# A change to a kernel

A Trainium2 kernel in raw Bass. Each change is traced through the code before it is run; then its result is given, and at the end why.

## The inputs

From the reference program:

~~~python
D_MODEL = 1024
BATCH = 1
SEQ = 512
DEPTH = 2
CHUNK = 64
Q_BLOCK = 128
N_A_LAYERS = DEPTH // 2
N_B_LAYERS = DEPTH - N_A_LAYERS
HEAD_DIM = 64
FOX_HEADS = D_MODEL // HEAD_DIM
DIFF_HEADS = D_MODEL // (2 * HEAD_DIM)
DIFF_V_DIM = 2 * HEAD_DIM
D_FF = 2816
CONV_WIDTH = 3
ROPE_THETA = 10000.0
LN_EPS = 1e-5
RMS_EPS = 1e-5
DN_ALPHA = (2 * DEPTH) ** 0.25
DN_BETA = (8 * DEPTH) ** -0.25
DEPTH_2 = 1
GRID_W = 64
N_Q_HEADS = 8
N_KV_HEADS = 2
Q_PER_KV = N_Q_HEADS // N_KV_HEADS
ATTN_WIDTH = N_Q_HEADS * HEAD_DIM
KV_WIDTH = N_KV_HEADS * HEAD_DIM
AXIAL_DIM = HEAD_DIM // 2
SSD_D_INNER = D_MODEL
SSD_HEADDIM = 64
SSD_HEADS = SSD_D_INNER // SSD_HEADDIM
SSD_GROUPS = 2
SSD_HEADS_PER_GROUP = SSD_HEADS // SSD_GROUPS
SSD_STATE = 128
CONV_K = 5
CHUNK_2 = 128
CONV_CH = SSD_D_INNER + 2 * SSD_GROUPS * SSD_STATE
N_BRANCH = 2
D_FF_2 = ((8 * D_MODEL // 3 + 255) // 256) * 256
EPS = 1e-6
D_IN_PROJ = sum(IN_SPLITS)
_drawn_inputs = setup_inputs
def setup_inputs(seed=0):
    out = dict(first_inputs(seed))
    for name, value in second_inputs(seed + 1).items():
        if name != "x":
            out[name + "_2"] = value
    return out
def setup_inputs(seed=0):
    import zlib
    import numpy as np
    out = dict(_drawn_inputs(seed))
    spreads = {}
    factors = {'b_subln_g': 7.14,
     'ffn_conv_b': 3.825,
     'q_norm_2': 8.0,
     'k_norm_2': 8.0,
     'conv_b_2': 3.475}
    for name, (base, spread) in spreads.items():
        noise = np.random.default_rng([zlib.crc32(name.encode()), seed]).standard_normal(out[name].shape)
        drawn = base * np.exp(spread * noise) if base else spread * noise
        out[name] = __import__('jax').numpy.asarray(drawn.astype(out[name].dtype))
    for name, factor in factors.items():
        out[name] = (out[name] * factor).astype(out[name].dtype)
    return out
~~~

## The kernel

This version passes the check below. Parts that the changes do not touch are left out, as marked.

~~~python
import math
import numpy as np
import concourse.bass as bass
from concourse import mybir
F32 = mybir.dt.float32
F32R = mybir.dt.float32r
BF16 = mybir.dt.bfloat16
ALU = mybir.AluOpType
ACT = mybir.ActivationFunctionType
AX = mybir.AxisListType.X
S = 512
D = 1024
KT = 8
FF = 22
ALPHA = 4.0 ** 0.25
LAM_INIT = 0.8 - 0.6 * math.exp(-0.3)
NEG = -1.0e30
LAGS = (0, 2, 3, 5)
RATES = (1.0, 0.6, 1.1, 0.3)
FIRST = 16640
def rng(a, b):
    return list(range(a, b))
def halves(h):
    return [64 * h + 2 * d + e for e in range(2) for d in range(32)]
def turned(h):
    return [64 * h + x for x in rng(0, 16) + rng(32, 48) + rng(16, 32) + rng(48, 64)]
# ... lines 27 to 70 left out
def unit_places():
    at, out = 0, {}
    for key, parts in unit_table().items():
        kt, n = parts[0][2], sum(len(p[3]) for p in parts)
        out[key] = (at, kt, n)
        at += 128 * kt * n
    return out, at
# ... lines 78 to 96 left out
    mean = np.full((128, 128), 1.0 / D, np.float32)
    blk = np.kron(np.eye(2), np.full((64, 64), 1.0 / 64)).astype(np.float32)
# ... lines 99 to 115 left out
class Queue:
    def __init__(self, sem, chained, eng):
        self.sem, self.n, self.chained, self.eng, self.seen = sem, 0, chained, eng, {}
    def op(self, fn, *after, inc=True, chain=True):
        if self.eng is not None:
            waits = list(flat(after))
            if self.chained and chain and self.n:
                waits.append((self.sem, self.n))
            need = {}
            for sem, v in waits:
                if v > self.seen.get(sem.name, 0) and v > need.get(sem.name, (None, 0))[1]:
                    need[sem.name] = (sem, v)
            for name, (sem, v) in need.items():
                self.eng.wait_ge(sem, v)
                self.seen[name] = v
            ins = fn(self.eng)
            if inc:
                ins.then_inc(self.sem, 1)
        if inc:
            self.n += 1
        return (self.sem, self.n)
    def last(self):
        return (self.sem, self.n) if self.n else None
def flat(x):
    for y in x:
        if y is None:
            continue
        if isinstance(y, list) or (isinstance(y, tuple) and y and (y[0] is None or isinstance(y[0], (list, tuple)))):
            yield from flat(y)
        elif isinstance(y, tuple) and len(y) == 2:
            yield y
def program(nc, xT, wall, small, cfp, cmask, outT, order, mem, turn, engine):
    places, _ = unit_places()
# ... lines 149 to 151 left out
    if True:
        def sem(name):
            if name not in mem:
                mem[name] = nc.alloc_semaphore(name=name)
            return mem[name]
# ... lines 157 to 162 left out
        PE, AC, DV, PO, SP = (Queue(q, c, engine if turn == n else None) for q, c, n in (
            (s_pe, False, "pe"), (s_act, True, "act"), (s_dve, True, "dve"), (s_pool, True, "pool"), (None, False, "sp")))
        def sp(fn, *after):
            SP.op(fn, *after, inc=False)
        def at(name, n, dt, off, parts=128):
            if name not in mem:
                mem[name] = nc.alloc_sbuf_tensor_at(name, [parts, n], dt, offset=FIRST + off)
            return mem[name]
        K = 1024
        base = 0
        FP = at("FP", 3200, F32, base)
        MK = at("MK", 1408, BF16, base + 12800)
        MKF = at("MKF", 1408, F32, 100 * K)
        SM = at("SM", nsm, F32, base + 15616)
        base = 15616 + nsm * 4
        base = (base + 63) // 64 * 64
        TN = at("TN", 128, F32, base)
        base += 512
        LAMT = at("LAMT", 64, F32, base)
        base += 256
        NEGC = at("NEGC", 64, F32, base)
        base += 256
        RAW = [at(f"RAW{i}", 2048, F32, base + 8 * K * i) for i in range(2)]
        base += 16 * K
        HI = [at(f"HI{i}", 2048, F32R, base + 8 * K * i) for i in range(2)]
        base += 16 * K
        LO = [at(f"LO{i}", 2048, F32R, base + 8 * K * i) for i in range(2)]
        base += 16 * K
        XH = at("XH", 4096, F32R, base)
        YH = at("YH", 4096, F32, base)
        base += 16 * K
        XL = at("XL", 4096, F32R, base)
        YL = at("YL", 4096, F32, base)
# ... lines 196 to 198 left out
        if "PS" not in mem:
            mem["PS"] = [nc.alloc_psum_tensor(f"PS{i}", [128, 512], F32) for i in range(8)]
        PS = mem["PS"]
        IDN, UPP, LOW, MEAN, BLK, ONE = (FP[:, 128 * i:128 * i + 128] for i in range(6))
        ONE512 = FP[:, 640:1152]
        COSA, SINA, COSB, SINB = (FP[:, 1152 + 512 * i:1664 + 512 * i] for i in range(4))
        IDB, CAUS, CHNK = (MK[:, 128 * i:128 * i + 128] for i in range(3))
        MF, MB = MK[:, 384:896], MK[:, 896:1408]
        def col(name, j=0, n=1):
            a = sm[name][0]
            return SM[:, a + j:a + j + n]
        def blk(t, j, w=512):
            return t[:, w * j:w * j + w]
        free = [None] * 8
        def marks():
            return [PE.last(), AC.last(), DV.last(), PO.last()]
        xtok = [None] * 8
        def split(src, h, l, *after):
            a = AC.op(lambda e: e.activation(h, src, ACT.Copy), *after)
            d = DV.op(lambda e: e.tensor_tensor(l, src, h.bitcast(F32), ALU.subtract), a)
            return d
        XF = at("XF", 4096, F32, 120 * K)
        sp(lambda e: e.dma_start(XF[:, 0:1024], xT[:, 0:1024]).then_inc(s_xa, 16))
        sp(lambda e: e.dma_start(XF[:, 1024:4096], xT[:, 1024:4096]).then_inc(s_x, 16))
        sp(lambda e: e.dma_start(SM[:, :], small).then_inc(s_in, 16))
        sp(lambda e: e.dma_start(FP[:, :], cfp).then_inc(s_in, 16))
        sp(lambda e: e.dma_start(MKF[:, :], cmask).then_inc(s_in, 16))
        INP = (s_in, 48)
        for j in range(8):
            xtok[j] = split(blk(XF, j), blk(XH, j), blk(XL, j), (s_xa, 16) if j < 2 else (s_x, 16))
        DV.op(lambda e: e.tensor_copy(MK[:, :], MKF[:, :]), INP)
        DV.op(lambda e: e.memset(NEGC[:, 0:1], 1e-5))
        DV.op(lambda e: e.memset(NEGC[:, 1:2], 1e-6))
        CONST = DV.op(lambda e: e.memset(NEGC[:, 2:3], 1.0))
        EPS5, EPS6 = NEGC[:, 0:1], NEGC[:, 1:2]
# ... lines 234 to 236 left out
        def load_raw(i):
            key = order[i]
            off, kt, n = places[key]
            r = RAW[i % 2]
            src = wall[off:off + 128 * kt * n].rearrange("(p n) -> p n", p=128)
            sp(lambda e: e.dma_start(r[:, 0:kt * n], src).then_inc(s_raw[i % 2], 16), raw_free[i % 2])
        def split_steps(i):
            off, kt, n = places[order[i]]
# ... lines 245 to 266 left out
        def part_step(n):
            if parts_due[0] is not None:
                parts_due[1] += n
                if parts_due[1] >= 2.5:
                    parts_due[1] -= 2.5
                    next(parts_due[0], None)
        def take(key):
# ... lines 274 to 287 left out
            def release(t):
                part_free[i % 2] = t
            return HI[i % 2], LO[i % 2], kt, n, (lambda k: made[i][k // 2]), release
        def mm(out, a, b, start, stop, *after, inc=False):
            return PE.op(lambda e: e.matmul(out, a, b, start=start, stop=stop), *after, inc=inc)
        def tr(out, src, ident, *after, inc=False):
            return PE.op(lambda e: e.transpose(out, src, ident), *after, inc=inc)
        lin_bank = [0, [0, 1, 2, 3, 4, 7]]
        def pick():
            b = lin_bank[1][lin_bank[0] % len(lin_bank[1])]
            lin_bank[0] += 1
            return b
        beside = [None, 0.0, 0.0]
        def alongside(gen, rate):
            beside[0], beside[1], beside[2] = gen, rate, 0.0
        def tick(n=1.0):
            part_step(n)
            if beside[0] is not None:
                beside[2] += n * beside[1]
                while beside[2] >= 1.0:
                    beside[2] -= 1.0
                    next(beside[0], None)
        def until(cond):
            while not cond():
                next(beside[0])
        def drain():
            if beside[0] is not None:
                for _ in beside[0]:
                    pass
            beside[0] = None
        def lin_fm(keys, xh, xl, xt, widths=(128, 128), together=False):
            banks = [pick() for _ in widths]
            parts = [take(key) for key in keys]
            total = sum(p[2] for p in parts)
            toks = [None] * len(widths)
            at_k = []
            for p, (hi, lo, kt, n, ready, release) in enumerate(parts):
                at_k += [(p, k) for k in range(kt)]
            def step(j, kk):
                p, k = at_k[kk]
                hi, lo, kt, n, ready, release = parts[p]
                c, w, b = sum(widths[:j]), widths[j], banks[j]
                wh, wl = hi[:, k * n + c:k * n + c + w], lo[:, k * n + c:k * n + c + w]
                o = PS[b][0:w, :]
                mm(o, wh, xh(kk), kk == 0, False, ready(k), xt(kk), free[b] if kk == 0 else None)
                mm(o, wh, xl(kk), False, False)
                toks[j] = mm(o, wl, xh(kk), False, kk == total - 1, inc=(k == kt - 1))
                tick()
            if together:
                for kk in range(total):
                    for j in range(len(widths)):
                        step(j, kk)
            else:
                for j in range(len(widths)):
                    for kk in range(total):
                        step(j, kk)
            for p in parts:
                p[5](toks[-1])
            return list(zip(banks, toks))
# ... lines 347 to 379 left out
        def norm_bufs(off):
            return {n: at(f"{n}_{off}_{len(used)}", 512, F32, off + 2048 * i)
                    for i, n in enumerate(("SQ", "A1", "A2", "MS", "RS", "T1", "T2"))}
        def acc_step(nb, j, y, tok, mean, squares=True):
            sq, a1, a2 = nb["SQ"][:, :], nb["A1"][:, :], nb["A2"][:, :]
            prev = nb.get("tok")
            t = []
            if mean:
                if j == 0:
                    t.append(PO.op(lambda e: e.tensor_copy(a1, y), tok, prev))
                else:
                    t.append(PO.op(lambda e: e.tensor_tensor(a1, a1, y, ALU.add), tok))
            if j == 0:
                t.append(AC.op(lambda e: e.activation(a2, y, ACT.Square), tok, prev))
            else:
                s = AC.op(lambda e: e.activation(sq, y, ACT.Square), tok, nb.get("sqfree"))
                u = PO.op(lambda e: e.tensor_tensor(a2, a2, sq, ALU.add), s, nb["t"])
                nb["sqfree"] = u
                t.append(u)
            nb["t"] = t
            return t
        def stats(nb, eps, mean):
            b1, b2 = 5, 6
            rs, ms = nb["RS"][:, :], nb["MS"][:, :]
            if mean:
                t1 = mm(PS[b1][:, :], MEAN, nb["A1"][:, :], True, True, nb["t"], free[b1], CONST, inc=True)
            t2 = mm(PS[b2][:, :], MEAN, nb["A2"][:, :], True, True, nb["t"], free[b2], CONST, inc=True)
            if mean:
                a = AC.op(lambda e: e.activation(ms, PS[b1][:, :], ACT.Square), t1)
                d = DV.op(lambda e: e.tensor_tensor(ms, PS[b2][:, :], ms, ALU.subtract), t2, a)
                a = AC.op(lambda e: e.activation(rs, ms, ACT.Sqrt, bias=eps), d)
            else:
                a = AC.op(lambda e: e.activation(rs, PS[b2][:, :], ACT.Sqrt, bias=eps), t2)
                d = a
            free[b2] = d
            r = DV.op(lambda e: e.reciprocal(rs, rs), a)
            nb["tok"] = [t2]
            return r
        def residual_tile(j, bank, tok):
            y, yl = blk(YH, j), blk(YL, j)
            d = DV.op(lambda e: e.scalar_tensor_tensor(out=yl, in0=blk(XL, j).bitcast(F32), scalar=ALPHA, in1=PS[bank][:, :],
                                                       op0=ALU.mult, op1=ALU.add), tok)
            free[bank] = d
            return DV.op(lambda e: e.scalar_tensor_tensor(out=y, in0=blk(XH, j).bitcast(F32), scalar=ALPHA, in1=yl,
                                                          op0=ALU.mult, op1=ALU.add))
        def layer_norm(nb, g, b, final=None, post=None):
            r = stats(nb, EPS5, True)
            t1 = [nb["T1"][:, :], nb["T2"][:, :]]
            tfree = [None, None]
            for j in range(8):
                y, t = blk(YH, j), t1[j % 2]
                d = DV.op(lambda e: e.tensor_tensor(t, PS[5][:, :], y, ALU.subtract), r, tfree[j % 2], marks() if j == 0 else None)
                free[5] = d
                d = DV.op(lambda e: e.tensor_tensor(t, t, nb["RS"][:, :], ALU.mult))
                x = final(j) if final else t
                a = AC.op(lambda e: e.activation(x, t, ACT.Identity, bias=col(b, j), scale=NG[g][:, j:j + 1]), d)
                if post:
                    tfree[j % 2] = [a]
                    post(j, a)
                else:
                    tfree[j % 2] = xtok[j] = split(x, blk(XH, j), blk(XL, j), a)
        NG = {}
        for i, g in enumerate(("ln_attn_g0", "ln_ffn_g0", "ln_attn_g1", "ln_ffn_g1")):
            o = TN[:, 8 * i:8 * i + 8]
            NG[g] = o
            DV.op(lambda e, o=o, g=g: e.tensor_scalar(o, col(g, 0, 8), -1.0, None, ALU.mult), INP)
        XHk, XLk, XTk = (lambda k: blk(XH, k)), (lambda k: blk(XL, k)), (lambda k: xtok[k])
        def staggered(items, stages, lags):
            for n in range(len(items) + lags[-1]):
                for s in reversed(range(len(stages))):
                    if 0 <= n - lags[s] < len(items):
                        yield from stages[s](items[n - lags[s]])
        def fox():
            o = R0
            V = at("aV", 4096, F32, o); o += 16 * K
            OT = at("aO", 4096, F32, o); o += 16 * K
            QK = at("aQK", 2048, F32, o); o += 8 * K
            L = at("aL", 1024, F32, o); o += 4 * K
            P = at("aP", 1024, F32, o); o += 4 * K
            PT = at("aPT", 1024, F32, o); o += 4 * K
            NB = at("aNB", 1024, F32, o); o += 4 * K
            OH = at("aOH", 4096, F32R, o); o += 16 * K
            OL = at("aOL", 4096, F32R, o); o += 16 * K
            FZ = at("aFZ", 2560, F32, o, 16); o += 10 * K
            MX = at("aMX", 64, F32, o); o += 256
            NM = at("aNM", 64, F32, o); o += 256
            SU = at("aSU", 64, F32, o); o += 256
            RC = at("aRC", 64, F32, o); o += 256
# ... lines 468 to 479 left out
            vtok = [None] * 4
            def vunit(i):
                def evac(c, ps, tok):
                    dst = V[:, 1024 * c + 256 * i:1024 * c + 256 * i + 256]
                    vtok[i] = AC.op(lambda e: e.activation(dst, ps[:, 0:256], ACT.Copy), tok)
                    return vtok[i]
                lin_tm(("av", i), XHk, XLk, XTk, evac)
            qkfree = [None, None]
            qktok = [None, None]
            def qkunit(hp):
                r = lin_fm([("aqk", hp)], XHk, XLk, XTk)
                s = hp % 2
                (b0, t0), (b1, t1) = r
                q, k = QK[:, 1024 * s:1024 * s + 512], QK[:, 1024 * s + 512:1024 * s + 1024]
                a = AC.op(lambda e: e.activation(q, PS[b0][:, :], ACT.Copy), t0, qkfree[s])
                d = DV.op(lambda e: e.tensor_copy(k, PS[b1][:, :]), t1, qkfree[s])
                free[b0], free[b1] = a, d
                qktok[s] = [a, d]
# ... lines 498 to 505 left out
            done = [0]
            def ap(t, h):
                s, r = (h // 2) % 2, slice(64 * (h % 2), 64 * (h % 2) + 64)
                return QK[r, 1024 * s + 512 * t:1024 * s + 512 * t + 512]
# ... lines 510 to 566 left out
            def turn(it):
                h, i = it
                if h % 2 and i == 3:
                    j, tb = h // 2, tbank()
                    for c in range(4):
                        t = tr(PS[tb][:, 128 * c:128 * c + 128], OT[:, 1024 * c + 128 * j:1024 * c + 128 * j + 128], IDN,
                               free[tb], state["o"], inc=(c == 3))
                    free[tb] = ohtok[j] = split(PS[tb][:, :], blk(OH, j), blk(OL, j), t)
                    yield
            tbn = [0]
            def tbank():
                tbn[0] += 1
                return 4 + tbn[0] % 2
# ... lines 580 to 596 left out
        def attn_out(name, oh, ol, ot, g, b):
            nb = norm_bufs(R0)
            for i in range(4):
                for j, (bank, tok) in enumerate(lin_fm([(name, i)], oh, ol, ot)):
                    d = residual_tile(2 * i + j, bank, [tok, marks()] if i == 0 and j == 0 else tok)
                    acc_step(nb, 2 * i + j, blk(YH, 2 * i + j), d, True)
            layer_norm(nb, g, b)
        def ffn_up(names, conv, hh, hl, tmp, act_fn):
            htok = [None] * FF
            tfree = [None] * 2
            start = marks()
            for j in range(FF):
                (bg, tg), (bv, tv) = lin_fm([(names, j)], XHk, XLk, XTk)
                u = j % 2
                g, v = tmp[:, 1024 * u:1024 * u + 512], tmp[:, 1024 * u + 512:1024 * u + 1024]
                if conv is None:
                    a = AC.op(lambda e: e.activation(g, PS[bg][:, :], ACT.Silu), tg, tfree[u], start)
                    free[bg] = a
                    d = DV.op(lambda e: e.tensor_tensor(g, g, PS[bv][:, :], ALU.mult), a, tv)
                    free[bv] = d
                else:
                    for x, bank, tok, f in ((g, bg, tg, j), (v, bv, tv, FF + j)):
                        w = [col(f"cw{conv}{t}", f) for t in range(3)]
                        a = AC.op(lambda e, x=x, w=w, bank=bank, f=f: e.activation(
                            x, PS[bank][:, :], ACT.Identity, bias=col(f"cb{conv}", f), scale=w[2]), tok, tfree[u], start)
                        for t in (1, 2):
                            d = DV.op(lambda e, x=x, w=w, bank=bank, t=t: e.scalar_tensor_tensor(
                                out=x[:, t:512], in0=PS[bank][:, 0:512 - t], scalar=w[2 - t], in1=x[:, t:512],
                                op0=ALU.mult, op1=ALU.add), a)
                        free[bank] = d
                    a = AC.op(lambda e: e.activation(g, g, ACT.Silu), d)
                    d = PO.op(lambda e: e.tensor_tensor(g, g, v, ALU.mult), a, d)
                htok[j] = split(g, blk(hh, j), blk(hl, j), d)
                tfree[u] = htok[j]
            return htok
        def ffn_down(name, hh, hl, htok, evac):
            for i in range(4):
                r = lin_long([(name, i, p) for p in range(3)], lambda k: blk(hh, k), lambda k: blk(hl, k), lambda k: htok[k])
                for j, (bank, tok) in enumerate(r):
                    evac(2 * i + j, bank, tok)
        def ffn_layer(lay, g, b):
# ... lines 638 to 644 left out
            def evac(j, bank, tok):
                d = residual_tile(j, bank, [tok, st])
                acc_step(nb, j, blk(YH, j), d, True)
            ffn_down("dn" + lay, hh, hl, htok, evac)
            return nb
        def rotate(src, dst, rot, t1, cos, sin, tok, dfree, tfree, psum_bank=None):
            for a_, b_ in ((0, 32), (32, 0), (64, 96), (96, 64)):
                a = AC.op(lambda e, a_=a_, b_=b_: e.activation(rot[a_:a_ + 32, :], src[b_:b_ + 32, :], ACT.Copy), tok, tfree)
            d = DV.op(lambda e: e.tensor_tensor(t1, src, cos, ALU.mult), a, tfree)
            if psum_bank is not None:
                free[psum_bank] = d
            p = PO.op(lambda e: e.tensor_tensor(rot, rot, sin, ALU.mult), a)
            return PO.op(lambda e: e.tensor_tensor(dst, t1, rot, ALU.add), d, dfree)
        def diff():
            o = R0
            V = at("bV", 4096, F32, o); o += 16 * K
            OB = at("bO", 4096, F32, o); o += 16 * K
            QK = at("bQK", 2048, F32, o); o += 8 * K
            ROT = at("bROT", 2048, F32, o); o += 8 * K
            P = at("bP", 2048, F32, o); o += 8 * K
            PT = at("bPT", 1024, F32, o); o += 4 * K
            OH = at("bOH", 4096, F32R, o); o += 16 * K
            OL = at("bOL", 4096, F32R, o); o += 16 * K
            TT = at("bTT", 512, F32, o); o += 2 * K
            ST = at("bST", 512, F32, o); o += 2 * K
            start = marks()
            MX, NM, SU, RC = (ST[:, 64 * i:64 * i + 64] for i in range(4))
            MS = ST[:, 256:288]
# ... lines 673 to 679 left out
            gs = lm[:, 8:9]
            DV.op(lambda e: e.tensor_scalar(gs, col("subln"), 1.0 - LAM_INIT, None, ALU.mult))
            vtok = [None] * 4
            def vunit(i):
                def evac(c, ps, tok):
                    dst = V[:, 1024 * c + 256 * i:1024 * c + 256 * i + 256]
                    vtok[i] = AC.op(lambda e: e.activation(dst, ps[:, 0:256], ACT.Copy), tok, start)
                    return vtok[i]
                lin_tm(("bv", i), XHk, XLk, XTk, evac)
            qkfree, qktok, rfree = [None, None], [None, None], [None, None]
            def qkunit(h):
                s = h % 2
                r = lin_fm([("bqk", h)], XHk, XLk, XTk)
                toks = []
                for x, (bank, tok) in enumerate(r):
                    dst = QK[:, 1024 * s + 512 * x:1024 * s + 512 * x + 512]
                    rot, t1 = ROT[:, 1024 * x:1024 * x + 512], ROT[:, 1024 * x + 512:1024 * x + 1024]
                    p = rotate(PS[bank][:, :], dst, rot, t1, COSA, SINA, [tok, start], qkfree[s], rfree[x], bank)
                    rfree[x] = p
                    toks.append(p)
                qktok[s] = toks
            ptfree = [None, None]
# ... lines 702 to 771 left out
            def turns(h0, h1):
                ms = MS[:, 4 * h0:4 * h1]
                a = AC.op(lambda e: e.activation(ms, ms, ACT.Sqrt, bias=EPS5, scale=1.0 / 128), state["o", h1 - 1])
                d = DV.op(lambda e: e.reciprocal(ms, ms), a)
                for h in range(h0, h1):
                    for c in range(4):
                        x = OB[:, 1024 * c + 128 * h:1024 * c + 128 * h + 128]
                        d = DV.op(lambda e: e.tensor_scalar(x, x, MS[:, 4 * h + c:4 * h + c + 1], None, ALU.mult))
                    for c in range(4):
                        t = tr(PS[6][:, 128 * c:128 * c + 128], OB[:, 1024 * c + 128 * h:1024 * c + 128 * h + 128], IDN,
                               free[6], d, inc=(c == 3))
                    f = DV.op(lambda e: e.tensor_scalar(TT[:, :], PS[6][:, :], gs, None, ALU.mult), t, ohtok[h - 1] if h else None)
                    free[6] = f
                    ohtok[h] = split(TT[:, :], blk(OH, h), blk(OL, h), f)
                    yield
            def turn(it):
                if it in ((3, 3), (7, 3)):
                    yield from turns(it[0] - 3, it[0] + 1)
            lin_bank[1] = [0, 1]
            items = [(h, i) for h in range(8) for i in range(4)]
            vunit(0)
            units["v"] = 1
            alongside(staggered(items, [scores, mix, values, turn], LAGS), RATES[1])
            for kind, i in [("q", 0), ("q", 1), ("v", 1), ("q", 2), ("q", 3), ("v", 2), ("q", 4), ("q", 5), ("v", 3),
                            ("q", 6), ("q", 7)]:
                if kind == "q":
                    if i >= 2:
                        until(lambda: done[0] >= i - 1)
                    qkunit(i)
                else:
                    vunit(i)
                units[kind] = i + 1
            drain()
            lin_bank[1] = [0, 1, 2, 3, 4, 7]
            return (lambda k: blk(OH, k)), (lambda k: blk(OL, k)), (lambda k: ohtok[k]), o
        def rms_apply(nb, src, tok, gain):
            r = stats(nb, EPS6, False)
            ts = [nb["T1"][:, :], nb["T2"][:, :]]
            tfree = [None, None]
            for j in range(8):
                t = ts[j % 2]
                d = DV.op(lambda e: e.scalar_tensor_tensor(out=t, in0=blk(src, j), scalar=col(gain, j), in1=nb["RS"][:, :],
                                                           op0=ALU.mult, op1=ALU.mult), r, tfree[j % 2], marks() if j == 0 else None)
                tfree[j % 2] = xtok[j] = split(t, blk(XH, j), blk(XL, j), d)
        def second(XR, nb0):
            O0 = R0 + 16 * K
            rms_apply(nb0, XR, None, "n1pre")
            o = O0
            OTH = at("cOTH", 2048, F32R, o); o += 8 * K
            OTL = at("cOTL", 2048, F32R, o); o += 8 * K
            DT = at("cDT", 128, F32, o); o += 512
            ADT = at("cADT", 128, F32, o); o += 512
            ACS = at("cACS", 128, F32, o); o += 512
            NAC = at("cNAC", 128, F32, o); o += 512
            EAC = at("cEAC", 128, F32, o); o += 512
            TOT = at("cTOT", 128, F32, o); o += 512
            DSD = at("cDSD", 128, F32, o); o += 512
            CD = at("cCD", 128, F32, o); o += 512
            EA = at("cEA", 32, F32, o); o += 128
            SS = at("cSS", 32, F32, o); o += 128
            E0 = o
            QQ = at("cQ", 2560, F32, o); o += 10 * K
            V = at("cV", 512, F32, o); o += 2 * K
            OT = at("cO", 2048, F32, o); o += 8 * K
            P = at("cP", 1024, F32, o); o += 4 * K
            PT = at("cPT", 1024, F32, o); o += 4 * K
            ROT = at("cROT", 2560, F32, o); o += 10 * K
            ST = at("cST", 128, F32, o); o += 512
            start = marks()
            MX, NM, SU, RC = (ST[:, 32 * i:32 * i + 32] for i in range(4))
            vt = []
            def evac(c, ps, tok):
                a = AC.op(lambda e: e.activation(V[:, 128 * c:128 * c + 128], ps[:, 0:128], ACT.Copy), tok, start)
                d = DV.op(lambda e: e.tensor_tensor(DT[:, 32 * c:32 * c + 32], ps[:, 128:160], col("dtb", 0, 32), ALU.add), a)
                vt.append(a)
                return d
# ... lines 848 to 859 left out
            def qk_tile(n, bank, tok, gain):
                T, SQ, R = ROT[:, 0:512], ROT[:, 512:1024], ROT[:, 1024:1536]
                rot, t1 = ROT[:, 1536:2048], ROT[:, 2048:2560]
                a = AC.op(lambda e: e.activation(SQ, PS[bank][:, :], ACT.Square), tok, start, rt[0])
                m = mm(PS[6][:, :], BLK, SQ, True, True, a, free[6], inc=True)
                a = AC.op(lambda e: e.activation(R, PS[6][:, :], ACT.Sqrt, bias=EPS6), m)
                free[6] = a
                DV.op(lambda e: e.reciprocal(R, R), a)
                d = DV.op(lambda e: e.scalar_tensor_tensor(out=T, in0=PS[bank][:, :], scalar=col(gain), in1=R,
                                                           op0=ALU.mult, op1=ALU.mult))
                free[bank] = d
                qt[n] = rt[0] = rotate(T, blk(QQ, n), rot, t1, COSB, SINB, d, None, rt[0])
# ... lines 872 to 880 left out
            def scores(it):
                h, i = it
                n, rows = 4 * h + i, slice(64 * (h // 4), 64 * (h // 4) + 64)
                u, bank = n % 2, 2 + n % 2
                q, k = QQ[rows, 512 * (h % 4) + 128 * i:512 * (h % 4) + 128 * i + 128], QQ[rows, 2048:2560]
                t = mm(PS[bank][:, :], q, k, True, True, free[bank], qt[h % 4], qt[4], inc=True)
                DV.op(lambda e: e.tensor_reduce(MX[:, n:n + 1], PS[bank][:, :], AX, ALU.max), t, start)
                d = DV.op(lambda e: e.tensor_scalar(NM[:, n:n + 1], MX[:, n:n + 1], -0.125, None, ALU.mult))
                state[n] = free[bank] = AC.op(lambda e: e.activation(
                    blk(P, u), PS[bank][:, :], ACT.Exp, bias=NM[:, n:n + 1], scale=0.125, accum_out=SU[:, n:n + 1]), d, pfree[u])
                yield
# ... lines 892 to 921 left out
            def turn(it):
                h, i = it
                if h % 2 and i == 3:
                    j = h // 2
                    for c in range(4):
                        t = tr(PS[6][:, 128 * c:128 * c + 128], OT[:, 512 * c + 128 * j:512 * c + 128 * j + 128], IDN,
                               free[6], state["o"], inc=(c == 3))
                    free[6] = ohtok[j] = split(PS[6][:, :], blk(OTH, j), blk(OTL, j), t)
                    yield
            o2 = o
            BC = at("cBC", 2048, F32, o2); o2 += 8 * K
            BT = at("cBT", 1024, F32, o2); o2 += 4 * K
            XS = at("cXS", 4096, F32, o2); o2 += 16 * K
            CVT = at("cCVT", 1024, F32, o2); o2 += 4 * K
            CTH = FP[:, 1152:2176]
# ... lines 937 to 986 left out
            Y = at("cY", 4096, F32, o); o += 16 * K
            CB = at("cCB", 1024, F32, o); o += 4 * K
            RF = at("cRF", 1024, F32, o, 16); o += 4 * K
            EM = at("cEM", 2048, F32, o); o += 8 * K
            XD = at("cXD", 1024, F32, o); o += 4 * K
            assert o <= E0 + 36 * K
            o = o2 - 4 * K
            PRV = FP[:, 1152:3200]
            XW = at("cXW", 1024, F32, o); o += 4 * K
            YT_ = at("cYT", 512, F32, E0 + 36 * K)
# ... lines 997 to 1123 left out
                def evac(c, ps, tok):
                    if c == 0:
                        until(lambda: sdone[0] >= 4 * i + 4)
                    z, z2 = XW[:, 512 * (c % 2):512 * (c % 2) + 256], XW[:, 512 * (c % 2) + 256:512 * (c % 2) + 512]
                    y = Y[:, 1024 * c + 256 * i:1024 * c + 256 * i + 256]
                    a = AC.op(lambda e: e.activation(z, ps[:, 0:256], ACT.Tanh, scale=0.5), tok, zfree[c % 2], z0)
                    d = DV.op(lambda e: e.scalar_tensor_tensor(out=z2, in0=z, scalar=1.0, in1=ps[:, 0:256],
                                                               op0=ALU.add, op1=ALU.mult), a)
                    zfree[c % 2] = DV.op(lambda e: e.tensor_tensor(y, y, z2, ALU.mult), d)
                    return d
# ... lines 1134 to 1148 left out
            YTH = at("cYTH", 4096, F32R, yo)
            YTL = at("cYTL", 4096, F32R, yo + 16 * K)
            TT = at("cTT", 1024, F32, yo + 32 * K)
# ... lines 1152 to 1161 left out
            MIXH = at("cMXH", 4096, F32R, yo + 36 * K)
            MIXL = at("cMXL", 4096, F32R, E0)
            SG = FP[:, 1152:3200]
# ... lines 1165 to 1199 left out
            def evac_y(j, bank, tok, first):
                y = blk(YH, j)
                a = AC.op(lambda e: e.activation(y, PS[bank][:, :], ACT.Copy), tok, first)
                free[bank] = a
                acc_step(nb, j, y, a, False)
            for i in range(4):
                for j, (bank, tok) in enumerate(lin_fm([("co", i)], lambda k: blk(MIXH, k), lambda k: blk(MIXL, k), lambda k: mtok[k])):
                    evac_y(2 * i + j, bank, tok, st)
            r = stats(nb, EPS6, False)
            nb2 = norm_bufs(yo + 14 * K)
            nb2["tok"] = st
            for j in range(8):
                y, x = blk(YH, j), blk(XR, j)
                DV.op(lambda e: e.scalar_tensor_tensor(out=y, in0=y, scalar=col("n1post", j), in1=nb["RS"][:, :],
                                                       op0=ALU.mult, op1=ALU.mult), r)
                d = DV.op(lambda e: e.tensor_tensor(x, x, y, ALU.add))
                acc_step(nb2, j, x, d, False)
            rms_apply(nb2, XR, None, "n2pre")
            st = marks()
            hh = at("HH2", 512 * FF, F32R, O0)
            hl = at("HL2", 512 * FF, F32R, O0 + 44 * K)
            tmp = FP[:, 1152:3200]
            htok = ffn_up_2(hh, hl, tmp, st)
            nb = norm_bufs_at([FP[:, 1152 + 512 * i:1664 + 512 * i] for i in range(4)], NBX)
            st = marks()
            nb["tok"] = st
            def evac(j, bank, tok):
                y = blk(YH, j)
                a = AC.op(lambda e: e.activation(y, PS[bank][:, :], ACT.Copy), tok, st)
                free[bank] = a
                acc_step(nb, j, y, a, False)
            ffn_down("dn2", hh, hl, htok, evac)
            r = stats(nb, EPS6, False)
            outs = []
            for j in range(8):
                y, x = blk(YH, j), blk(XR, j)
                DV.op(lambda e: e.scalar_tensor_tensor(out=y, in0=y, scalar=col("n2post", j), in1=nb["RS"][:, :],
                                                       op0=ALU.mult, op1=ALU.mult), r)
                d = DV.op(lambda e: e.tensor_tensor(x, x, y, ALU.add))
                sp(lambda e, j=j, x=x: e.dma_start(outT[:, 512 * j:512 * j + 512], x).then_inc(s_out, 16), d)
        NBX = None
        def norm_bufs_at(aps, _):
            names = ("SQ", "A2", "RS", "T1")
            class Whole:
                def __init__(self, ap):
                    self.ap = ap
                def __getitem__(self, k):
                    return self.ap
            return {n: Whole(a) for n, a in zip(names, aps)} | {"A1": Whole(aps[3]), "MS": Whole(aps[3]), "T2": Whole(aps[3])}
        def ffn_up_2(hh, hl, tmp, st):
            return ffn_up("up2", None, hh, hl, tmp, st)
        oh, ol, ot, _ = fox()
        attn_out("ao", oh, ol, ot, "ln_attn_g0", "ln_attn_b0")
        nb = ffn_layer("0", "", "")
        layer_norm(nb, "ln_ffn_g0", "ln_ffn_b0")
        oh, ol, ot, _ = diff()
        attn_out("bo", oh, ol, ot, "ln_attn_g1", "ln_attn_b1")
        nb = ffn_layer("1", "", "")
        XR = at("XR", 4096, F32, R0)
# ... lines 1259 to 1270 left out
        def _(e):
            program(nc, *args, order, mem, "sp", e)
        @block.tensor
        def _(e):
            program(nc, *args, order, mem, "pe", e)
        @block.scalar
        def _(e):
            program(nc, *args, order, mem, "act", e)
        @block.vector
        def _(e):
            program(nc, *args, order, mem, "dve", e)
        @block.gpsimd
        def _(e):
            program(nc, *args, order, mem, "pool", e)
def kernel(**inputs):
# ... lines 1286 to 1302 left out
    def put(name, v, rep=False):
        o, n = sm[name]
        v = np.asarray(v)
        small[:, o:o + n] = np.broadcast_to(v.reshape(1, n), (128, n)) if rep else v.reshape(n, 128).T
# ... lines 1307 to 1333 left out
    aps = [nc.dram_tensor(k, v.shape, mybir.dt.from_np(v.dtype), kind="ExternalInput").ap() for k, v in arrays.items()]
    out = nc.dram_tensor("outT", (128, 8 * S), F32, kind="ExternalOutput").ap()
# ... lines 1336 to 1340 left out
~~~

## The check

Each version is built for the chip and then run in the instruction-level simulator with its race detector on. The run must end, and the outputs must be finite and agree with the reference within bounds. A version can fail by a data race, a semaphore race, a deadlock, NaN or inf, wrong values, a read of memory that it has not written, or a refusal by the build. The simulator fills memory that was never written with NaN and refuses most reads of bytes that still belong to an earlier tile. The race detector takes semaphore waits and drains, with what follows from them, as order. Queue order serves between TensorE's matmuls and transposes, except in the row-tile case below; on another engine it does not order a compute instruction's write after an earlier compute instruction's read, whatever the distance. It also counts as data races, when nothing orders them, two engines on one PSUM bank and 32-partition quadrant, reads included; two matmuls from different row tiles of one tiling mode into one bank and quadrant; and two Pool instructions in which different Q7 cores both read or both write the same 16 partitions, the cores being counted from each operand's start partition. A wait on an engine's compute instruction covers its earlier compute instructions. Most reads of SBUF or PSUM bytes last written under another tensor's name are refused, padding included.

## Change 1, to the kernel above

~~~diff
--- before.py
+++ after.py
@@ -213,10 +213,9 @@
         def marks():
             return [PE.last(), AC.last(), DV.last(), PO.last()]
         xtok = [None] * 8
-        def split(src, h, l, *after):
+        def split(src, h, l, *after, rest=None):
             a = AC.op(lambda e: e.activation(h, src, ACT.Copy), *after)
-            d = DV.op(lambda e: e.tensor_tensor(l, src, h.bitcast(F32), ALU.subtract), a)
-            return d
+            return (rest or DV).op(lambda e: e.tensor_tensor(l, src, h.bitcast(F32), ALU.subtract), a)
         XF = at("XF", 4096, F32, 120 * K)
         sp(lambda e: e.dma_start(XF[:, 0:1024], xT[:, 0:1024]).then_inc(s_xa, 16))
         sp(lambda e: e.dma_start(XF[:, 1024:4096], xT[:, 1024:4096]).then_inc(s_x, 16))
@@ -380,41 +379,53 @@
         def norm_bufs(off):
             return {n: at(f"{n}_{off}_{len(used)}", 512, F32, off + 2048 * i)
                     for i, n in enumerate(("SQ", "A1", "A2", "MS", "RS", "T1", "T2"))}
-        def acc_step(nb, j, y, tok, mean, squares=True):
+        def acc_step(nb, j, y, tok, mean):
             sq, a1, a2 = nb["SQ"][:, :], nb["A1"][:, :], nb["A2"][:, :]
             prev = nb.get("tok")
-            t = []
-            if mean:
-                if j == 0:
+            if j == 0:
+                t = [AC.op(lambda e: e.activation(a2, y, ACT.Square), tok, prev)]
+                if mean:
                     t.append(PO.op(lambda e: e.tensor_copy(a1, y), tok, prev))
+            else:
+                t = [AC.op(lambda e: e.activation(sq, y, ACT.Square), tok, nb.get("sqfree"))]
+                if j < 7:
+                    u = PO.op(lambda e: e.tensor_tensor(a2, a2, sq, ALU.add), t[0], nb["t"])
+                    nb["sqfree"] = u
+                    t.append(u)
+                    if mean:
+                        t.append(PO.op(lambda e: e.tensor_tensor(a1, a1, y, ALU.add), tok))
                 else:
-                    t.append(PO.op(lambda e: e.tensor_tensor(a1, a1, y, ALU.add), tok))
-            if j == 0:
-                t.append(AC.op(lambda e: e.activation(a2, y, ACT.Square), tok, prev))
-            else:
-                s = AC.op(lambda e: e.activation(sq, y, ACT.Square), tok, nb.get("sqfree"))
-                u = PO.op(lambda e: e.tensor_tensor(a2, a2, sq, ALU.add), s, nb["t"])
-                nb["sqfree"] = u
-                t.append(u)
+                    nb["last"] = y
+                    t += [tok, nb["t"]]
             nb["t"] = t
             return t
         def stats(nb, eps, mean):
             b1, b2 = 5, 6
-            rs, ms = nb["RS"][:, :], nb["MS"][:, :]
+            m2, var, rs = TN[:, 32:36], TN[:, 36:40], TN[:, 40:44]
+            AC.op(lambda e: e.activation(TN[:, 44:45], NEGC[:, 2:3], ACT.Sqrt), CONST)
+            a1, a2, sq, last = nb["A1"], nb["A2"], nb["SQ"], nb["last"]
+            for c in range(4):
+                s = slice(128 * c, 128 * c + 128)
+                if mean:
+                    mm(PS[b2][:, 4 + c:5 + c], a1[:, s], MEAN[:, 0:1], True, False, nb["t"], free[b2], CONST)
+                    mm(PS[b2][:, 4 + c:5 + c], last[:, s], MEAN[:, 0:1], False, True)
+                mm(PS[b2][:, c:c + 1], a2[:, s], MEAN[:, 0:1], True, False, nb["t"], free[b2], CONST)
+                t2 = mm(PS[b2][:, c:c + 1], sq[:, s], MEAN[:, 0:1], False, True, inc=True)
             if mean:
-                t1 = mm(PS[b1][:, :], MEAN, nb["A1"][:, :], True, True, nb["t"], free[b1], CONST, inc=True)
-            t2 = mm(PS[b2][:, :], MEAN, nb["A2"][:, :], True, True, nb["t"], free[b2], CONST, inc=True)
-            if mean:
-                a = AC.op(lambda e: e.activation(ms, PS[b1][:, :], ACT.Square), t1)
-                d = DV.op(lambda e: e.tensor_tensor(ms, PS[b2][:, :], ms, ALU.subtract), t2, a)
-                a = AC.op(lambda e: e.activation(rs, ms, ACT.Sqrt, bias=eps), d)
+                mm(PS[b1][:, :], MEAN, a1[:, :], True, False, free[b1])
+                t1 = mm(PS[b1][:, :], MEAN, last, False, True, inc=True)
+                a = AC.op(lambda e: e.activation(m2, PS[b2][:, 4:8], ACT.Square), t2, nb_rs[0])
+                d = DV.op(lambda e: e.tensor_tensor(var, PS[b2][:, 0:4], m2, ALU.subtract), a)
+                a = AC.op(lambda e: e.activation(var, var, ACT.Sqrt, bias=eps), d)
             else:
-                a = AC.op(lambda e: e.activation(rs, PS[b2][:, :], ACT.Sqrt, bias=eps), t2)
-                d = a
-            free[b2] = d
-            r = DV.op(lambda e: e.reciprocal(rs, rs), a)
-            nb["tok"] = [t2]
-            return r
+                a = AC.op(lambda e: e.activation(var, PS[b2][:, 0:4], ACT.Sqrt, bias=eps), t2, nb_rs[0])
+            r = DV.op(lambda e: e.reciprocal(rs, var), a, nb_rs[0])
+            for c in range(4):
+                t = mm(PS[b2][:, 128 * c:128 * c + 128], rs[:, c:c + 1].to_broadcast([128, 128]), IDN, True, True, r, inc=(c == 3))
+            nb_rs[0] = t
+            nb["tok"] = [t]
+            return [t, t1] if mean else t
+        nb_rs = [None]
         def residual_tile(j, bank, tok):
             y, yl = blk(YH, j), blk(YL, j)
             d = DV.op(lambda e: e.scalar_tensor_tensor(out=yl, in0=blk(XL, j).bitcast(F32), scalar=ALPHA, in1=PS[bank][:, :],
@@ -424,20 +435,19 @@
                                                           op0=ALU.mult, op1=ALU.add))
         def layer_norm(nb, g, b, final=None, post=None):
             r = stats(nb, EPS5, True)
-            t1 = [nb["T1"][:, :], nb["T2"][:, :]]
-            tfree = [None, None]
+            ts = [nb[n][:, :] for n in ("T1", "T2", "RS")]
+            tfree = [None] * 3
             for j in range(8):
-                y, t = blk(YH, j), t1[j % 2]
-                d = DV.op(lambda e: e.tensor_tensor(t, PS[5][:, :], y, ALU.subtract), r, tfree[j % 2], marks() if j == 0 else None)
-                free[5] = d
-                d = DV.op(lambda e: e.tensor_tensor(t, t, nb["RS"][:, :], ALU.mult))
+                y, t = blk(YH, j), ts[j % 3]
+                DV.op(lambda e: e.tensor_tensor(t, PS[5][:, :], y, ALU.subtract), r, tfree[j % 3], marks() if j == 0 else None)
+                free[5] = free[6] = d = DV.op(lambda e: e.tensor_tensor(t, t, PS[6][:, :], ALU.mult))
                 x = final(j) if final else t
                 a = AC.op(lambda e: e.activation(x, t, ACT.Identity, bias=col(b, j), scale=NG[g][:, j:j + 1]), d)
                 if post:
-                    tfree[j % 2] = [a]
+                    tfree[j % 3] = a
                     post(j, a)
                 else:
-                    tfree[j % 2] = xtok[j] = split(x, blk(XH, j), blk(XL, j), a)
+                    tfree[j % 3] = xtok[j] = split(x, blk(XH, j), blk(XL, j), a, rest=PO)
         NG = {}
         for i, g in enumerate(("ln_attn_g0", "ln_ffn_g0", "ln_attn_g1", "ln_ffn_g1")):
             o = TN[:, 8 * i:8 * i + 8]
@@ -606,7 +616,7 @@
             tfree = [None] * 2
             start = marks()
             for j in range(FF):
-                (bg, tg), (bv, tv) = lin_fm([(names, j)], XHk, XLk, XTk)
+                (bg, tg), (bv, tv) = lin_fm([(names, j)], XHk, XLk, XTk, together=(j == 0))
                 u = j % 2
                 g, v = tmp[:, 1024 * u:1024 * u + 512], tmp[:, 1024 * u + 512:1024 * u + 1024]
                 if conv is None:
@@ -689,7 +699,7 @@
             qkfree, qktok, rfree = [None, None], [None, None], [None, None]
             def qkunit(h):
                 s = h % 2
-                r = lin_fm([("bqk", h)], XHk, XLk, XTk)
+                r = lin_fm([("bqk", h)], XHk, XLk, XTk, together=(h == 0))
                 toks = []
                 for x, (bank, tok) in enumerate(r):
                     dst = QK[:, 1024 * s + 512 * x:1024 * s + 512 * x + 512]
@@ -789,10 +799,10 @@
                     yield from turns(it[0] - 3, it[0] + 1)
             lin_bank[1] = [0, 1]
             items = [(h, i) for h in range(8) for i in range(4)]
-            vunit(0)
-            units["v"] = 1
+            qkunit(0)
+            units["q"] = 1
             alongside(staggered(items, [scores, mix, values, turn], LAGS), RATES[1])
-            for kind, i in [("q", 0), ("q", 1), ("v", 1), ("q", 2), ("q", 3), ("v", 2), ("q", 4), ("q", 5), ("v", 3),
+            for kind, i in [("v", 0), ("q", 1), ("v", 1), ("q", 2), ("q", 3), ("v", 2), ("q", 4), ("q", 5), ("v", 3),
                             ("q", 6), ("q", 7)]:
                 if kind == "q":
                     if i >= 2:
@@ -806,13 +816,14 @@
             return (lambda k: blk(OH, k)), (lambda k: blk(OL, k)), (lambda k: ohtok[k]), o
         def rms_apply(nb, src, tok, gain):
             r = stats(nb, EPS6, False)
-            ts = [nb["T1"][:, :], nb["T2"][:, :]]
-            tfree = [None, None]
+            ts = [nb[n][:, :] for n in ("T1", "T2", "RS")]
+            tfree = [None] * 3
             for j in range(8):
-                t = ts[j % 2]
-                d = DV.op(lambda e: e.scalar_tensor_tensor(out=t, in0=blk(src, j), scalar=col(gain, j), in1=nb["RS"][:, :],
-                                                           op0=ALU.mult, op1=ALU.mult), r, tfree[j % 2], marks() if j == 0 else None)
-                tfree[j % 2] = xtok[j] = split(t, blk(XH, j), blk(XL, j), d)
+                t = ts[j % 3]
+                free[6] = d = DV.op(lambda e: e.scalar_tensor_tensor(
+                    out=t, in0=blk(src, j), scalar=col(gain, j), in1=PS[6][:, :], op0=ALU.mult, op1=ALU.mult),
+                    r, tfree[j % 3], marks() if j == 0 else None)
+                tfree[j % 3] = xtok[j] = split(t, blk(XH, j), blk(XL, j), d, rest=PO)
         def second(XR, nb0):
             O0 = R0 + 16 * K
             rms_apply(nb0, XR, None, "n1pre")
@@ -1210,9 +1221,9 @@
             nb2["tok"] = st
             for j in range(8):
                 y, x = blk(YH, j), blk(XR, j)
-                DV.op(lambda e: e.scalar_tensor_tensor(out=y, in0=y, scalar=col("n1post", j), in1=nb["RS"][:, :],
+                DV.op(lambda e: e.scalar_tensor_tensor(out=y, in0=y, scalar=col("n1post", j), in1=PS[6][:, :],
                                                        op0=ALU.mult, op1=ALU.mult), r)
-                d = DV.op(lambda e: e.tensor_tensor(x, x, y, ALU.add))
+                free[6] = d = DV.op(lambda e: e.tensor_tensor(x, x, y, ALU.add))
                 acc_step(nb2, j, x, d, False)
             rms_apply(nb2, XR, None, "n2pre")
             st = marks()
@@ -1233,7 +1244,7 @@
             outs = []
             for j in range(8):
                 y, x = blk(YH, j), blk(XR, j)
-                DV.op(lambda e: e.scalar_tensor_tensor(out=y, in0=y, scalar=col("n2post", j), in1=nb["RS"][:, :],
+                DV.op(lambda e: e.scalar_tensor_tensor(out=y, in0=y, scalar=col("n2post", j), in1=PS[6][:, :],
                                                        op0=ALU.mult, op1=ALU.mult), r)
                 d = DV.op(lambda e: e.tensor_tensor(x, x, y, ALU.add))
                 sp(lambda e, j=j, x=x: e.dma_start(outT[:, 512 * j:512 * j + 512], x).then_inc(s_out, 16), d)
~~~

### Trace

1. Hunks in order.
- `split`: `rest` picks the engine of the subtract into `l`.
- `acc_step`: j = 7 skips the Pool adds and keeps `nb["last"]`, `SQ`. Touches `A1`, `A2`, `SQ`.
- `stats`: one-column matmuls into PS[6] columns 0:8, the mean into PS[5], new `TN[:, 32:45]`, four broadcast matmuls into PS[6], token `nb_rs`.
- `layer_norm`: three buffers `T1`, `T2`, `RS`; reads PS[6]; `rest=PO`.
- `ffn_up` and `qkunit`: `together` on the first trip.
- `diff`: `qkunit(0)` and `vunit(0)` swap.
- `rms_apply`: as `layer_norm`.
- `n1post`, `n2post` loops: read PS[6]; the first sets `free[6]`.

2. `acc_step`, j = 0: ScalarE writes `a2`, Pool writes `a1`. j = 1: ScalarE writes `sq`; the Pool add waits `t[0]` and `nb["t"]`, which holds the write of `a2`. j = 2 to 7: the Square waits `sqfree`, the last Pool read of `sq`. j = 7: `t` = [Square, `tok`, the j = 6 list]. Does `flat` lose a nested token? It recurses into lists and yields each (sem, n) pair, so the matmuls wait on the writers of `sq`, `last`, `a2` and `a1`. Both removed Pool adds were only consumed through `nb["t"]`.

3. Accumulation in bank 6. For c = 0: column 4 start then add, column 0 start then add; c = 3 uses columns 7 and 3. Can a start clear an open group's bits? The Trainium skill, PSUM — Partial Sum Buffer, states that a first matmul clears the bank's bits but not its data, and that matmuls complete in program order. Each pair closes before the next start, so finished columns keep their sums. Values: out[m] = Σ over partitions of `a2[p, 128c+m]`/1024 plus the `sq` part, the mean square of token 128c+m over 8 × 128 features. Operands are all F32, lhsT [128,128], rhs [128,1], output [128,1].

4. `TN` columns. `NG` holds 0:32, the new scalars 32:45 of 128. Each is written before it is read: `m2` by ScalarE, `var` by VectorE or ScalarE, `rs` by VectorE. The definition of `lm` is left out. The extra Sqrt reads `NEGC[:, 2:3]` after `CONST` and follows the earlier ScalarE instruction through the chain wait. Overwrites: `m2` and `rs` wait `nb_rs[0]`, the last broadcast matmul, which itself waited on the reciprocal `r` that read `var`; the VectorE read of `m2` precedes `r` on the chained queue.

5. Engines on bank 6 inside `stats`. ScalarE reads 4:8 after `t2` (c = 3, the last write); `t1` goes to bank 5. VectorE reads 0:4 after `a`. The broadcast matmuls wait `r`, which follows `d` by chain and the ScalarE reads through `a`. With `mean` false, ScalarE reads after `t2` and `r` waits `a`. The bank has one engine at a time.

6. Broadcast matmul: out[m, n] = Σ_k rs[k, c] · IDN[k, n] = rs[n, c], so column 128c+n holds token 128c+n on all partitions. The four outputs are separate start-and-stop matmuls on disjoint columns. The stationary operand has a free step of 0 in F32; dim 0 still steps one row. The Trainium skill does not say whether a zero step is accepted there, so a refusal stays possible and unproven.

7. `free[6]` between calls. `stats` no longer sets it. `layer_norm` sets `free[5] = free[6] = d`, which covers the subtract by chain; `rms_apply` and `n1post` set it per trip. In `n1post`, `stats(nb2)` waits `free[b2]` = the j = 7 add, after the last PS[6] read. `n2post` is the last user of the bank. `qk_tile`, `turns` and `turn` all wait `free[6]` before writing.

8. `layer_norm` rotation: j = 0, 1, 2 use T1, T2, RS; j = 3 reuses T1 and waits `tfree[0]`, the Pool subtract of j = 0, which waited the Copy, which followed the Identity. j = 7 uses T2 and waits j = 4. Each VectorE op has one PSUM input. `RS` is now written before any read. Does the ScalarE write of `XH` race with earlier readers? j = 0 waits `marks()`. The Pool write of `blk(XL, j)` follows through `a`. `last` = `blk(YH, 7)` shares its bytes with `blk(XH, 7)`; without `post` the j = 7 Copy overwrites it, after the j = 7 subtract, which waits `r`. With `post`, `tfree` = `a`; `final` and `post` are left out.

9. Pool subtract: inputs `t` and `h.bitcast(F32)` and output `l` all lie in SBUF, start at partition 0 and span 128, so each Q7 core keeps its own 16 partitions; the queue is chained. `fox`, `diff` and `second` call `split` on PSUM without `rest`, staying on VectorE. The output dtype is F32R; the Trainium skill does not say whether Pool may write it.

10. Aliasing after a norm. The last readers of T1, T2, RS at `R0` are now Pool ops. Who overwrites `R0` next? After an `attn_out` norm `ffn_layer` comes next; `diff` later writes `V` at `R0` after `start = marks()`, which includes `PO.last()`. Later phases also reach `xtok[7]` through their matmuls, and that Pool op covers the earlier ones. `ffn_up` waits `start` on its first ScalarE writes. `nb2` at `yo + 14K` against `nb`: the definition of `nb` is left out, but `RS` of `nb` is no longer read. `rms_apply(nb2)` waits `marks()` at j = 0. `norm_bufs_at` aliases T1, T2, A1, MS, yet that `nb` uses only `SQ` and `A2`.

11. `n1post`: VectorE overwrites `blk(YH, 7)`, which is `last`; with `mean` false no matmul reads `last`, and `r` follows all of `stats`. In `acc_step(nb2)` x is read by ScalarE after `d`; in `n2post` x is rewritten much later, behind `r`.

12. `together`: banks b0, b1 alternate per kk; each opens at kk = 0 with `free[b]` and the groups lie in different banks. `toks[j]` increments at k = 7 for both; the release takes `toks[-1]`, the last matmul. `ready(k)` is consumed in rising k; `take` is partly left out.

13. Order swap in `diff`. `qkunit(0)` runs before `alongside`, with banks [0, 1]; `rotate` waits `[tok, start]`. `vunit(0)` then ticks the staggered generator, with `units["q"]` = 1. `values` needs `vtok[0]`; `units`, `scores`, `values`, `lin_tm` and the making of `order` are left out, so the gate on `units["v"]` cannot be traced. The printed loop sets `units[kind] = i + 1` after each unit.

14. Weighing. No printed line gives an unordered access, a wrong sum or an unwritten read. Open points rest on unknown behaviour: the zero-step stationary operand, the Pool write of F32R (both refusals), and the unseen gate in step 13. The riskiest new access is the broadcast matmul overwriting PS[6] columns just read by ScalarE and VectorE, closed by its wait on `r` from `DV.op(lambda e: e.reciprocal(rs, var), a, nb_rs[0])`. The forecast is a pass, with a refusal the likeliest alternative.

Verdict before the run: it passes the check (chance of passing: 66 in 100).

### Result

The version was refused by the build.

~~~text
AssertionError: matmul output partition dimension mismatch: expected 512 (lhsT free dimension), but got 128
  line 412, in stats: mm(PS[b2][:, c:c + 1], a2[:, s], MEAN[:, 0:1], True, False, nb["t"], free[b2], CONST)
  line 291, in mm: return PE.op(lambda e: e.matmul(out, a, b, start=start, stop=stop), *after, inc=inc)
  line 131, in op: ins = fn(self.eng)
  line 291, in <lambda>: return PE.op(lambda e: e.matmul(out, a, b, start=start, stop=stop), *after, inc=inc)
~~~

## Trying a fix

The message says the stationary operand `a2[:, s]` has free size 512, while the output `PS[b2][:, c:c + 1]` has 128 partitions. `s` is 128 columns wide, so the slice did not take effect. The change set this off with `a1, a2, sq, last = nb["A1"], nb["A2"], nb["SQ"], nb["last"]`, which drops the `[:, :]` of the old matmuls. For buffers from `norm_bufs_at`, `nb["A2"]` is a `Whole`, whose `__getitem__` ignores its index and returns all 512 columns. The last norm of `second` uses such buffers, with `mean` false. `sq[:, s]` has the same slip, and `a1[:, s]` would too. The repair must supply access patterns before slicing. Doing so where `stats` fetches them serves both kinds of buffer; `last` is already one.

~~~diff
--- before.py
+++ after.py
@@ -404,5 +404,5 @@
             m2, var, rs = TN[:, 32:36], TN[:, 36:40], TN[:, 40:44]
             AC.op(lambda e: e.activation(TN[:, 44:45], NEGC[:, 2:3], ACT.Sqrt), CONST)
-            a1, a2, sq, last = nb["A1"], nb["A2"], nb["SQ"], nb["last"]
+            a1, a2, sq, last = nb["A1"][:, :], nb["A2"][:, :], nb["SQ"][:, :], nb["last"]
             for c in range(4):
                 s = slice(128 * c, 128 * c + 128)
~~~

`[:, :]` turns each `Whole` into its access pattern, and `[:, s]` then takes 128 of its 512 columns, matching the 128 output partitions; ordinary buffers keep the same bytes. No instruction, wait or space is added. The refusal hid everything after it: the Pool write of F32R, the simulated run, and the order swap in `diff`, whose gates are left out. The printed waits on banks 5 and 6 and on `TN` hold, so a pass is likelier. Chance of passing: 77 in 100.

The patched version passed the check.

The pass confirms that indexing before slicing gives `stats` operands that the build accepts, and that the Pool write of F32R and the order swap in `diff` also pass the check; the patched version was not run on a chip. The patch cures the fault for the check and gives up no part of the change. `return self.ap[k]` in `Whole` would be another place to mend. The hunks of the change were run only together.

## Why change 1 failed

The deciding rule is the build's own, stated by its message: the output of a plain matmul, one without a `perf_mode` such as DoubleRow, must have as many partitions as its `lhsT` has free elements. Before the change, the stationary operand in `stats` was always `MEAN`, and the buffers were indexed only with `[:, :]`, so an index that `Whole.__getitem__` ignored did no damage. Buffers from `norm_bufs` are real tensors and slice as written.

On a chip. The build refuses this version, so no program exists and nothing reaches a chip.

The trace in hindsight. Step 3 states "Operands are all F32, lhsT [128,128], rhs [128,1], output [128,1]" once for every caller, without checking what each `nb` holds. Step 10 visited the deciding function, "`norm_bufs_at` aliases T1, T2, A1, MS, yet that `nb` uses only `SQ` and `A2`", but asked only about aliasing. Setting the printed `return self.ap` beside the new `a2[:, s]` would have shown the wrong shape. Step 14's refusal candidates, the zero-step `to_broadcast` operand and the Pool write of F32R, were not the cause: the patched version keeps both, so the build and the simulator accept them. Step 9 also slips when it lists `diff` among the callers of `split` on PSUM: the printed call is `split(TT[:, :], blk(OH, h), blk(OL, h), f)`, and `TT` lies in SBUF; this has no bearing on the refusal.

To carry over. When a change starts to slice an argument that was earlier indexed only with `[:, :]`, follow every caller to the object it passes, wrappers with their own `__getitem__` included, and work out the matmul operand shapes per caller.
